# A change to a kernel

A Trainium2 kernel in raw Bass. Each change is traced through the code before it is run; then its result is given, and at the end why.

## The inputs

From the reference program:

~~~python
D_MODEL = 1024
BATCH = 1
SEQ = 256
DEPTH = 1
CHUNK = 64
Q_BLOCK = 128
HEAD_DIM = 64
D_MIX = D_MODEL
SB_HEADS = 8
SB_WIDTH = SB_HEADS * HEAD_DIM
RW_WIDTH = D_MIX - SB_WIDTH
RW_HEADS = RW_WIDTH // HEAD_DIM
DECAY_LORA = 64
AAA_LORA = 64
GATE_LORA = 128
RW_PROJ = 3 * RW_WIDTH + DECAY_LORA + AAA_LORA + GATE_LORA
PROJ_WIDTH = 3 * SB_WIDTH + RW_PROJ
D_FF = 2816
FFN_HALF = 0.5
RMS_EPS = 1e-6
LNX_EPS = 64e-5
GRID_W = 64
CTX_LEN = 256
EPS = 1e-6
N_HEADS = 8
HEAD_DIM_2 = D_MODEL // 16
QK_W = N_HEADS * 2 * HEAD_DIM_2
V_W = N_HEADS * 2 * HEAD_DIM_2
ATTN_SCALE = HEAD_DIM_2 ** -0.5
ROT_FREQS = HEAD_DIM_2 // 4
ROPE_BASE = 10000.0
LAMBDA_STD = 0.1
F_GROUPS = 4
F_GROUP_DIM = D_MODEL // 8
F_W = F_GROUPS * F_GROUP_DIM
Q_OFF = 0
K_OFF = Q_OFF + QK_W
V_OFF = K_OFF + QK_W
F_OFF = V_OFF + V_W
GA_OFF = F_OFF + F_W
GF_OFF = GA_OFF + D_MODEL
PROJ_W = GF_OFF + D_MODEL
N_GROUPS = 4
EXPERTS_PER_GROUP = 4
N_EXPERTS = N_GROUPS * EXPERTS_PER_GROUP
def setup_inputs(seed=0):
    out = dict(first_inputs(seed))
    for name, value in second_inputs(seed + 1).items():
        if name != "x":
            out[name + "_2"] = value
    return out
def setup_inputs(seed=0):
    import zlib
    import numpy as np
    out = dict(_drawn_inputs(seed))
    spreads = {}
    factors = {'sb_q_norm': 3.624,
     'sb_k_norm': 3.914,
     'rw_w2': 5.597,
     'rw_a0': 3.681,
     'rw_k_k': 4.615,
     'rw_k_a': 3.308,
     'rw_ln_w': 3.91,
     'rw_ln_b': 8.0,
     'norm_ffn2': 3.319,
     'b_mod_2': 3.524,
     'norm1_g_2': 8.0,
     'norm2_g_2': 6.545,
     'lam_q1_2': 64.0,
     'lam_k1_2': 64.0,
     'lam_q2_2': 5.192,
     'lam_k2_2': 4.702,
     'subln_g_2': 8.0,
     'b_router_group_2': 8.0,
     'b_router_expert_2': 8.0,
     'final_g_2': 8.106}
    for name, (base, spread) in spreads.items():
        noise = np.random.default_rng([zlib.crc32(name.encode()), seed]).standard_normal(out[name].shape)
        drawn = base * np.exp(spread * noise) if base else spread * noise
        out[name] = __import__('jax').numpy.asarray(drawn.astype(out[name].dtype))
    for name, factor in factors.items():
        out[name] = (out[name] * factor).astype(out[name].dtype)
    return out
~~~

## The kernel

This version passes the check below. Parts that the changes do not touch are left out, as marked.

~~~python
from contextlib import ExitStack
import numpy as np
import concourse.bass as bass
from concourse import mybir
P = 128
F32 = mybir.dt.float32
F32R = mybir.dt.float32r
U32 = mybir.dt.uint32
ACT = mybir.ActivationFunctionType
ALU = mybir.AluOpType
AX_X = mybir.AxisListType.X
T = 256
# ... lines 13 to 17 left out
HD = 64
# ... lines 19 to 116 left out
def build(nc, a, out):
    ctx = ExitStack()
    with ctx:
# ... lines 120 to 163 left out
        for group, events in shared.items():
            count = 0
            for name, n in events:
                base[name] = (group, count)
                count += n
        def S(name):
            group = base.get(name, (name, 0))[0]
            if group not in sems:
                sems[group] = ctx.enter_context(nc.semaphore(group))
            return sems[group]
        def W(name, n):
            before = base.get(name, (name, 0))[1]
            return S(name), n + before if before else n
        def sb(name, shape):
            return ctx.enter_context(nc.sbuf_tensor(name, shape, F32))
# ... lines 179 to 192 left out
        ps = ctx.enter_context(nc.psum_tensor("ps", [P, 8, 512], F32))
# ... lines 194 to 324 left out
        def blocks_of(ap, level, odd):
            return ap.rearrange("p (b two n) -> p b two n", two=2, n=2 ** level)[:, :, odd, :]
        def blocks_of_8(ap, level, odd):
            return ap.rearrange("p i (b two n) -> p i b two n", two=2, n=2 ** level)[:, :, :, odd, :]
# ... lines 329 to 345 left out
        f_t, four_t = tiles(14), tiles(14)
# ... lines 347 to 355 left out
        four_hi, four_lo = (AR(j).rearrange("p (k n) -> p k n", k=4) for j in (13, 14))
# ... lines 357 to 536 left out
        def _(pool):
# ... lines 538 to 552 left out
            for level in range(6):
                if level == 1:
                    pool.wait_ge(*W("gram_k", 4))
                for t in range(TT):
                    if level >= 2:
                        pool.wait_ge(*W("inv_x", 2 * (level - 2) + t + 1))
                        pool.wait_ge(*W("tt_added", 2 * (level - 2) + t + 1))
                    s8 = slice(8 * t, 8 * t + 8)
                    pool.tensor_tensor(level_a[level % 2][:, s8, :], ab_t[:, s8, :],
                                       C("levels")[:, level * CH:(level + 1) * CH].unsqueeze(1).broadcast_to(
# ... lines 563 to 574 left out
        def _(pe):
# ... lines 576 to 579 left out
            def mm(out_, lhsT, rhs, start=True, stop=True, group=False):
                return pe.matmul(out_, lhsT, rhs, start=start, stop=stop, skip_group_check=group)
# ... lines 582 to 600 left out
            def outward(tag, bank, w_hi_, w_lo_, by, low_half=None):
                for k0 in range(0, KT, by):
                    ks = range(k0, k0 + by)
                    f_of = lambda w, k, f: w[:, k, f * P:(f + 1) * P]
                    out_ = lambda f: ps[:, bank, f * T:(f + 1) * T]
                    for k in ks:
                        pe.wait_ge(*W(tag + "_hi", k + 1))
                        for f in range(2):
                            mm(out_(f), f_of(w_hi_, k, f), h_hi[:, k, :], start=k == 0 and f == 0, stop=False, group=True)
                    if low_half is not None:
                        pe.wait_ge(*low_half[k0 // by])
                    for k in ks:
                        for f in range(2):
                            mm(out_(f), f_of(w_lo_, k, f), h_hi[:, k, :], start=False, stop=False, group=True)
                    for k in ks:
                        pe.wait_ge(*W(tag + "_lo", k + 1))
                        for f in range(2):
                            m = mm(out_(f), f_of(w_hi_, k, f), h_lo[:, k, :], start=False, stop=k == KT - 1, group=True)
# ... lines 619 to 622 left out
            def mm3(out_, w, h, start=True, stop=True, group=False):
                for i, j in ((0, 0), (1, 0), (0, 1)):
                    m = pe.matmul(out_, w[i], h[j], start=start and i + j == 0, stop=stop and j == 1,
                                  skip_group_check=group)
                return m
            def ffn(n0, tag):
                def half(n, bank, it, first=False):
# ... lines 630 to 651 left out
                    for f in range(2):
                        for k in range(KT):
                            m = mm3(ps[:, bank, f * T:(f + 1) * T],
# ... lines 655 to 657 left out
                def down(i, it=None):
# ... lines 659 to 663 left out
                    for f, t, hs_ in last_first(i == FFC - 1, range(2)):
                        for h in hs_:
                            m = mm3(ps[:, 4 + 2 * t + h, :],
                                    [z[:, i % 2, f, t * P:(t + 1) * P] for z in (hid_hi, hid_lo)],
                                    [w[:, f, h * 512:(h + 1) * 512] for w in (hi_rows(n), lo_rows(n))],
                                    start=i == 0 and f == 0, stop=i == FFC - 1 and f == 1, group=True)
# ... lines 670 to 691 left out
            def out_rows(n0, c, fs=range(2)):
                weight(n0 + c)
                for f, t, hs_ in last_first(c == 3, fs):
                    lhs = mix[c // 2][:, 2 * (c % 2) + f, :]
                    for h in hs_:
                        m = mm(ps[:, 4 + 2 * t + h, :], lhs[:, t * P:(t + 1) * P],
                               rows(n0 + c)[:, f, h * 512:(h + 1) * 512],
                               start=c == 0 and f == 0, stop=c == 3 and f == 1, group=True)
# ... lines 700 to 703 left out
            def mod_part(i):
                vec_, part = divmod(i, 4)
                weight(N_WMOD + i)
                if i == 0:
                    pe.wait_ge(*W("c_padded", 2))
                    pe.wait_ge(*W("gram_k_masked", 8))
                if i == 16:
                    pe.wait_ge(*W("mod_kept", 1))
                w = slot(N_WMOD + i).rearrange("p (k n) -> p k n", k=2)
                at_ = 256 * (vec_ % 2)
                for k in range(2):
                    for j in range(4):
                        m = mm(ps[32 * j:32 * j + 32, 6 + vec_ // 2 % 2, at_:at_ + 256], c_pad[:, 2 * part + k, :],
                               w[:, k, 256 * j:256 * j + 256], start=part == 0 and k == 0,
                               stop=part == 3 and k == 1, group=True)
                m.then_inc(S("w_used"), 1)
# ... lines 720 to 745 left out
            def project(j, token_major=False):
# ... lines 747 to 756 left out
                for f in range(2):
                    for k in range(KT):
                        if token_major:
                            m = mm3(ps[:, j % 4, f * 256:(f + 1) * 256],
                                    [z[:, k, f * P:(f + 1) * P] for z in (h_hi, h_lo)], [z[:, k, :] for z in w],
                                    start=k == 0, stop=k == KT - 1)
                        else:
                            m = mm3(ps[:, j % 4, f * T:(f + 1) * T], [z[:, k, f * P:(f + 1) * P] for z in w],
# ... lines 765 to 837 left out
            def sb_scores(p):
# ... lines 839 to 841 left out
                for h in range(2):
                    rows_ = slice(h * HD, (h + 1) * HD)
                    mm(z_a[:, g, h, q, :], kn[rows_, p, 0:P], q_sb[rows_, p, :], start=q == 0, group=True)
                for h in range(2):
                    rows_ = slice(h * HD, (h + 1) * HD)
                    m = mm(z_b[:, h, p, :], kn[rows_, p, P:T], q_sb[rows_, p, P:T], start=p == 0, group=True)
                m.then_inc(S("sb_z"), 1)
            def sb_sums_a(g):
                pe.wait_ge(*W("sb_sp", 2 * g + 1))
                for q in range(2):
                    for h in range(2):
                        mm(z_a[:, g, h, q, :], C("neg_tri"), sb_a[:, g, h, q, :], start=False, group=True)
            def sb_sums_b(g):
                pe.wait_ge(*(W("sb_expo", 2) if g else W("sb_sp", 2)))
                for q in range(2):
                    for h in range(2):
                        sp_ = sb_b[:, h, 2 * g + q, :]
                        mm(z_a[:, g, h, q, P:T], C("neg_ones"), sp_, start=False, group=True)
                        m = mm(z_b[:, h, 2 * g + q, :], C("neg_tri"), sp_, start=False, group=True)
                m.then_inc(S("sb_sum"), 1)
            def sb_values(g):
                for q in range(2):
                    p = 2 * g + q
                    pe.wait_ge(*W("sb_att", 2 * g + 2))
                    for h in range(2):
                        o = ps[h * HD:(h + 1) * HD, 2 + g, q * T:(q + 1) * T]
                        v_ = v_sb[:, :, (2 * p + h) * HD:(2 * p + h + 1) * HD]
                        mm(o, v_[:, 0, :], sb_a[:, g, h, q, :], group=True)
                        m = mm(o[:, P:T], v_[:, 1, :], sb_b[:, h, p, :], start=False, group=True)
                m.then_inc(S("sb_o"), 1)
            def inv(level, t, what):
                if what == "x":
                    pe.wait_ge(*W("level_a", 2 * level + t + 1))
                    if level:
                        pe.wait_ge(*W("t_added", 2 * level + t - 1))
                for h in range(8):
                    i = 8 * t + h
                    w, r, bank = {"x": (level_a[level % 2], inv_t, t if level else 7), "t": (inv_tt, inv_x, 4 + t),
                                  "tt": (inv_x, inv_tt, 4 + t)}[what]
                    for q in range(2):
                        half = slice(q * CH, (q + 1) * CH)
                        if what == "x":
                            m = mm(ps[half, bank, h * CH:(h + 1) * CH], w[half, i, :], r[half, i, :])
                        else:
                            m = mm(ps[half, bank, h * CH // 2:(h + 1) * CH // 2], w[half, i, :],
                                   blocks_of(r[half, i, :], level, int(what == "tt")))
                m.then_inc(S("inv_" + what), 1)
            for p in range(4):
                sb_scores(p)
            for i in range(4):
                mod_part(i)
            pe.wait_ge(*W("inv_init", 2))
            inv(0, 0, "x")
            mod_part(4)
            mod_part(5)
            pe.wait_ge(*W("t_added", 1))
            inv(0, 1, "x")
            mod_part(6)
            sb_sums_a(0)
            sb_sums_b(0)
            mod_part(7)
            sb_sums_a(1)
            sb_sums_b(1)
            sb_values(0)
            pe.wait_ge(*W("sb_expo", 4))
            inv(1, 0, "x")
            sb_values(1)
            inv(1, 1, "x")
            pe.wait_ge(*W("sbo_sq", 2))
            four(4, lambda o, k: mm(o, head_mean, sq[:, k, :]), "sbo_ms")
            mod_part(8)
            mod_part(9)
            pe.wait_ge(*W("sbo_root", 1))
            for level in range(1, 6):
# ... lines 916 to 923 stand in the diff
                    inv(level, t, "t" if level < 5 else "tt")
            for c in range(NCH):
                t, base = c // 2, (c % 2) * CH
                rows_ = slice(base, base + CH)
                pe.wait_ge(*W("tt_added", 12))
                if c:
                    pe.wait_ge(*W("state", c))
                for h in range(8):
                    o = ps[rows_, 0, h * CH:(h + 1) * CH]
                    if c:
# ... lines 934 to 946 stand in the diff
                if c < NCH - 1:
                    for h in range(8):
                        o = ps[(h % 2) * HD:(h % 2 + 1) * HD, 4, (h // 2) * HD:(h // 2 + 1) * HD]
                        mm(o, b_tok[:, t, h * HD:(h + 1) * HD], u_z[:, c % 2, h * HD:(h + 1) * HD], stop=False)
                        m = mm(o, k_tok[:, t, h * HD:(h + 1) * HD], vz[:, c % 2, t, h * HD:(h + 1) * HD],
                               start=False)
                    m.then_inc(S("rec_state"), 1)
                if c >= 2:
                    pe.wait_ge(*W("y_kept", c - 1))
                for h in range(8):
                    o = ps[(h % 2) * HD:(h % 2 + 1) * HD, 2 + c % 2, (h // 2) * CH:(h // 2 + 1) * CH]
                    if c:
                        mm(o, state[:, c % 2, h // 2, :], arz[:, h % 2, h // 2, c, 1, :], stop=False)
                    mm(o, u_z[:, c % 2, h * HD:(h + 1) * HD], rb_t[:, 8 * t + h, :], start=c == 0, stop=False)
                    m = mm(o, vz[:, c % 2, t, h * HD:(h + 1) * HD], rk_t[:, 8 * t + h, :], start=False)
                m.then_inc(S("rec_y"), 1)
            pe.wait_ge(*W("y_kept", 4))
            four(0, lambda o, k: mm(o, head_mean, y_rw[:, k, :]), "y_mean")
            pe.wait_ge(*W("mod_kept", 3))
            pe.wait_ge(*W("sb_out", 4))
            out_rows(N_WOUT, 0, (0,))
            pe.wait_ge(*W("y_sq", 2))
            four(2, lambda o, k: mm(o, head_mean, sq[:, k, :]), "y_var")
            out_rows(N_WOUT, 0, (1,))
            out_rows(N_WOUT, 1)
            mod_turned()
            pe.wait_ge(*W("rw_out", 1))
            out_rows(N_WOUT, 2)
            out_rows(N_WOUT, 3)
            pe.wait_ge(*W("mod_cols", 3))
            pe.wait_ge(*W("y_root", 1))
            turn_apart("n3")
            ffn(N_FFN2, "f2")
            def product(j, group):
                n = N_WIN2 + j
                split_weight(n)
                if j >= 4:
                    pe.wait_ge(*W("ctx_copied", 3))
                    pe.wait_ge(*W("w2_copied", j - 1))
                b0 = 6 if j == 3 else 2 * (j % 2)
                if group == "v":
                    for t in range(4):
                        for k in range(KT):
                            m = mm3(ps[:, b0 + t // 2, (t % 2) * 256:(t % 2 + 1) * 256],
                                    [z[:, t // 2, k, (t % 2) * P:(t % 2 + 1) * P] for z in (both_hi, both_lo)],
                                    [hi_cols(n)[:, k, :], lo_cols(n)[:, k, :]], start=k == 0, stop=k == KT - 1)
                else:
                    for f in range(2):
                        for k in range(KT):
                            if group == "k":
                                o = ps[:, b0 + f, :]
                                h = [z[:, :, k, :] for z in (both_hi, both_lo)]
                            else:
                                o = ps[:, b0, f * T:(f + 1) * T]
                                h = [z[:, 1, k, :] for z in (both_hi, both_lo)]
                            m = mm3(o, [w[:, k, f * P:(f + 1) * P] for w in (hi_cols(n), lo_cols(n))], h,
                                    start=k == 0, stop=k == KT - 1)
                m.then_inc(S("w_used"), 1)
            def keys(j, c, sem):
                n = N_WIN2 + j
                split_weight(n)
                for f in range(2):
                    for k in range(KT):
                        m = mm3(ps[:, (3 if c else 0) + j, f * T:(f + 1) * T],
# ... lines 1011 to 1033 left out
            def gate(h, f):
# ... lines 1035 to 1038 left out
                for k in range(KT):
                    m = mm3(ps[:, 0, f * T:(f + 1) * T],
# ... lines 1041 to 1049 left out
                for t in range(TT):
                    pe.wait_ge(*W("att_a", 2 * h + t + 1))
                    if h:
                        pe.wait_ge(*W("att_t", 2 * (h - 1) + t + 1))
                    for k in range(4):
                        m = pe.transpose(ps[:, 2 + t, k * P:(k + 1) * P], att[h % 2][:, t, k * P:(k + 1) * P], ident)
                    m.then_inc(S("att_turned"), 1)
            def values(h):
                pe.wait_ge(*W("att_t", 2 * h + 2))
                pe.wait_ge(*W("lam_exp", 1))
                if h:
                    pe.wait_ge(*W("heads_kept", h))
                for t in range(TT):
                    for k in range(4):
                        m = mm(ps[:, 1, t * P:(t + 1) * P], att_t[h % 2][:, k, t * P:(t + 1) * P],
                               v_all[:, k, h * P:(h + 1) * P], start=k == 0, stop=k == 3)
                m.then_inc(S("att_o"), 1)
            for h in range(8):
                if h + 1 < 8:
                    scores(h + 1)
                gate(h, 0)
                if h:
                    values(h - 1)
                weights_by_key(h)
                gate(h, 1)
            values(7)
            pe.wait_ge(*W("w2_copied", 14))
            pe.wait_ge(*W("att_t", 16))
            for t in (1, 0):
                if t == 0:
                    pe.wait_ge(*W("w2_copied", 22))
                    pe.wait_ge(*W("heads_kept", 8))
                for g in range(4):
                    m = mm(ps[:, 2 * t + g // 2, (g % 2) * T:(g % 2 + 1) * T], f_t[:, g, t * P:(t + 1) * P],
                           C("dft_d"))
                    if g % 2:
                        m.then_inc(S("dft_1"), 1)
            def turn_heads(j):
                pe.wait_ge(*W("heads_scaled", j + 1))
                for h in range(2 * j, 2 * j + 2):
                    for t in range(TT):
                        m = pe.transpose(ps[:, 4 + j, (h % 2) * T + t * P:(h % 2) * T + (t + 1) * P],
                                         heads[:, t, h, :], ident)
                m.then_inc(S("heads_turned"), 1)
            pe.wait_ge(*W("att_p", 32))
            turn_heads(0)
            turn_heads(1)
            pe.wait_ge(*W("dft_mid", 4))
            dft_n = C("dft_n").rearrange("p (t c n) -> p t c n", t=TT, c=2)
            for g in range(4):
                for t in range(TT):
                    for c in range(2):
                        m = mm(ps[:, g // 2, (g % 2) * T:(g % 2 + 1) * T], dft_mid[:, t, g, c * P:(c + 1) * P],
                               dft_n[:, t, c, :], start=t == 0 and c == 0, stop=t == 1 and c == 1)
                if g % 2:
# ... lines 1105 to 1119 stand in the diff
                split_weight(n)
                for f in range(2):
                    for k in range(KT):
                        if c == 0 and f == 0:
                            pe.wait_ge(*W("heads_lo", k // 2 + 1))
                        m = mm3(ps[:, 4 + c, f * T:(f + 1) * T],
                                [w[:, k, f * P:(f + 1) * P] for w in (hi_cols(n), lo_cols(n))],
                                [heads_hi[:, k, :], heads_lo[:, k, :]], start=k == 0, stop=k == KT - 1)
                m.then_inc(S("w_used"), 1)
            for c in range(4):
                n = N_O2 + c
                split_weight(n)
                pe.wait_ge(*W("y_mix_lo", c + 1))
                for f, t in [(f, t) for t in range(TT) for f in range(2)] if c == 3 else [
                        (f, t) for f in range(2) for t in range(TT)]:
                    for h in range(2):
                        m = mm3(ps[:, 2 * t + h, :],
                                [y[:, 2 * c + f, t * P:(t + 1) * P] for y in (y_mix_hi, y_mix_lo)],
                                [w[:, f, h * 512:(h + 1) * 512] for w in (hi_rows(n), lo_rows(n))],
                                start=c == 0 and f == 0, stop=c == 3 and f == 1, group=True)
                    if c == 3 and (f, t) == (1, 0):
                        m.then_inc(S("row_part"), 1)
                        pe.wait_ge(*W("route_shift", 1))
                        mm(ps[:, 7, 0:20], ones, shift_sum).then_inc(S("route_bias"), 1)
                m.then_inc(S("w_used"), 1)
            for t in range(TT):
                for c in range(2):
                    pe.wait_ge(*W("x4_done", 2 * t + c + 1))
                    if t == 1 and c == 1:
                        pe.wait_ge(*W("route_c0", 1))
                    quarter = x[:, t, c * 512:(c + 1) * 512].rearrange("q (p k) -> q k p", k=4)
                    for k in range(4):
                        m = pe.transpose(ps[:, 4 + 2 * t + c, k * P:(k + 1) * P], quarter[:, k, :], ident)
                    m.then_inc(S("n5_turned"), 1)
            pe.wait_ge(*W("route_w", 1))
            for t in range(TT):
                pe.wait_ge(*(W("n5_cols_v", 2) if t else W("n5_cols_a", 2)))
                for c in range(2):
                    for g in range(4):
                        m = mm(ps[32 * g:32 * g + 32, 2 * t, 0:P], w_gain[:, 4 * c + g, :],
                               x4_t[:, 4 * c + g, t * P:(t + 1) * P], start=c == 0, stop=c == 1, group=True)
                m.then_inc(S("logits_t"), 1)
            for t in range(TT):
                pe.wait_ge(*(W("logits_kept_v", 1) if t else W("logits_kept_a", 1)))
                m = mm(ps[:, 1, 32 * t:32 * t + 20], logits_t[:, t * P:(t + 1) * P], C("fold")[:, 0:20])
            m.then_inc(S("logits"), 1)
            pe.wait_ge(*W("x4_done", 4))
            for t in range(TT):
                for h in range(2):
                    m = mm(ps[:, 4 + 2 * t + h, :], ident, x[:, t, h * 512:(h + 1) * 512], stop=False, group=True)
            m.then_inc(S("gathered"), 1)
            pe.wait_ge(*W("chosen", 1))
            before = C("causal")[:, 0:P]
            sel = rt(4).rearrange("p (t e) -> p t e", t=TT)
            mm(ps[:, 1, 0:32], before, rt(4), stop=False)
# ... lines 1175 to 1177 left out
            def scatter(n, h, sem=None):
                for t in range(TT):
                    for j, y in enumerate((y_hi, y_lo)):
                        if t == 0:
                            pe.wait_ge(*W(("y_hi", "y_lo")[j], n(h + 1, 2)))
                        m = mm(ps[:, 4 + 2 * t + h, :], pick_t[:, t, :], y[:, h, :], start=False, stop=False,
                               group=True)
# ... lines 1185 to 1190 left out
            def gather_two(ks):
                for k in ks:
# ... lines 1193 to 1210 left out
            def turn(pair, u):
                n = lambda a, per=1: nth(a, pair, u, per)
                for w in range(2):
                    for c in range(2):
# ... lines 1215 to 1220 left out
                        for k in range(4):
                            for e in range(2):
                                m = mm(ps[e * SLOTS:(e + 1) * SLOTS, w, :],
                                       h_sel[:, 4 * c + k, 1 - u, e * SLOTS:(e + 1) * SLOTS], two[e][k],
                                       start=c == 0 and k == 0, stop=c == 1 and k == 3, group=True)
# ... lines 1226 to 1258 left out
                for c in range(2):
# ... lines 1260 to 1262 left out
                    for f, h in (((0, 0), (0, 1), (1, 0), (1, 1)), ((0, 0), (1, 0), (0, 1), (1, 1)))[c]:
                        for e in range(2):
                            m = mm(ps[e * SLOTS:(e + 1) * SLOTS, 2 + h, :],
                                   hs_t[:, 2 * c + f, e * SLOTS:(e + 1) * SLOTS],
                                   two[e][f][:, h * 512:(h + 1) * 512], start=c == 0 and f == 0,
                                   stop=c == 1 and f == 1, group=True)
# ... lines 1269 to 1283 left out
        def _(act):
# ... lines 1285 to 1315 left out
            def norm_cols_hi(tag, gain, ks=range(KT)):
                for k in ks:
# ... lines 1318 to 1453 left out
                f(b_tok[:, t, :], ps[:, 4 + t, :], ACT.Copy).then_inc(S("b_tok"), 1)
            copy_out(11)
            act.wait_ge(*W("k_ms", 2))
            f(sb_sq_k, banks(6), ACT.Sqrt, bias=EPS_COL).then_inc(S("k_root"), 1)
            copy_out(12)
            act.wait_ge(*W("arz", 4))
            for t in range(TT):
                act.wait_ge(*W("k_turned", t + 1))
                f(k_tok[:, t, :], ps[:, 6 + t, :], ACT.Copy).then_inc(S("k_tok"), 1)
            bias_at = ROW_AT["b_mod_2"][0]
            gate_rows = a["rows"][:, bias_at:bias_at + 6 * D].rearrange("o (g v n) -> o g v n", g=2, v=3)
            for j in range(4):
                act.dma_start(gate_bias[32 * j:32 * j + 1, :, :],
                              gate_rows[:, :, 2, 256 * j:256 * (j + 1)]).then_inc(S("gate_bias"), 16)
            def sb_exp(j, part):
                f(part, part, ACT.Exp, scale=-1.0).then_inc(S("sb_exp"), 1)
            def sb_log(j, part):
                act.wait_ge(*W("sb_exp", j + 1))
                f(part, part, ACT.Ln, bias=1.0).then_inc(S("sb_ln"), 1)
            def sb_weights(g):
                for j, part in enumerate((sb_a[:, g], sb_b[:, :, 2 * g:2 * g + 2, :])):
                    act.wait_ge(*W("sb_expo", 2 * g + j + 1))
                    f(part, part, ACT.Exp).then_inc(S("sb_att"), 1)
            def keep_mod(b):
                act.wait_ge(*W("w_used", N_WMOD + 8 * (b + 1)))
                f(mod_rows[:, 512 * b:512 * (b + 1)], ps[:, 6 + b % 2, :], ACT.Copy).then_inc(S("mod_kept"), 1)
            act.wait_ge(*W("sb_z", 2))
            f(sb_a[:, 0], z_a[:, 0], ACT.Abs).then_inc(S("sb_abs"), 1)
            act.wait_ge(*W("sb_abs", 1))
            sb_exp(0, sb_a[:, 0])
            act.wait_ge(*W("sb_z", 4))
            f(sb_b, z_b, ACT.Abs).then_inc(S("sb_abs"), 1)
            act.wait_ge(*W("sb_abs", 2))
            sb_exp(1, sb_b)
            act.wait_ge(*W("sb_size", 1))
            sb_exp(2, sb_a[:, 1])
            sb_log(0, sb_a[:, 0])
            sb_log(1, sb_b)
            sb_log(2, sb_a[:, 1])
            sb_weights(0)
            sb_weights(1)
            for j in range(2):
                act.wait_ge(*W("sb_o", j + 1))
                f(sq[:, 2 * j:2 * j + 2, :], ps[:, 2 + j, :].rearrange("p (f n) -> p f n", f=2),
                  ACT.Square).then_inc(S("sbo_sq"), 1)
            f(mix[0], banks(2), ACT.Copy).then_inc(S("sb_kept"), 1)
            keep_mod(0)
            for level in range(1, 6):
                if level == 2:
                    act.wait_ge(*W("sbo_ms", 2))
                    f(kn, banks(4), ACT.Sqrt, bias=EPS_COL).then_inc(S("sbo_root"), 1)
                for t in range(TT):
                    i = 2 * level + t
                    act.wait_ge(*W("inv_x", i + 1))
                    if level > 1:
# ... lines 1509 to 1515 stand in the diff
                act.wait_ge(*W("u_zero", 1))
                f(rhs_z[rows_, c % 2, :], ps[rows_, 0, :], ACT.Copy).then_inc(S("rhs_kept"), 1)
# ... lines 1518 to 1523 stand in the diff
                f(sq[:, 2 * j:2 * j + 2, :], y_c[:, 2 * j:2 * j + 2, :], ACT.Square).then_inc(S("y_sq"), 1)
            act.wait_ge(*W("y_var", 2))
            f(y_n, banks(2), ACT.Sqrt, bias=LNX_COL).then_inc(S("y_root"), 1)
            for t in range(TT):
                act.dma_start(ctx_x[:, t, :], a["ctx_2"][t * P:(t + 1) * P, :]).then_inc(S(f"ctx_in{t}"), 16)
            for n in range(HI_RING):
                split(N_FFN2 + n)
            act.wait_ge(*W("gates_biased", 4))
            for j in range(4):
                gates = mod_rows.rearrange("p (v n) -> p v n", n=256)[32 * j:32 * j + 1, 2:6:3, :]
                act.dma_start(gate_row[:, :, 256 * j:256 * (j + 1)], gates).then_inc(S("gates_out"), 16)
            act.wait_ge(*W("gates_out", 64))
            act.dma_start(gb[:, :, :], gate_row[0].partition_broadcast(P)).then_inc(S("gates_kept"), 16)
            norm("n3")
            norm_cols_hi("n3", lambda k: V("norm_ffn2", k))
            for t in range(TT):
                act.wait_ge(*W(f"ctx_in{t}", 16))
                f(A(23 + t), ctx_x[:, t, :], ACT.Square, accum_out=small[:, 22 + t:23 + t]).then_inc(S("ctx_ss"), 1)
                act.wait_ge(*W("ctx_ss", t + 1))
                f(small[:, 24 + t:25 + t], small[:, 22 + t:23 + t], ACT.Sqrt, scale=1.0 / D,
                  bias=EPS_COL).then_inc(S("ctx_root"), 1)
            def mod(j, k):
                return modc[:, 8 * j + k:8 * j + k + 1]
            def ctx_columns():
                act.wait_ge(*W("mod_cols", 3))
                act.wait_ge(*W("ctx_turned", 4))
                for k in range(4, 8):
                    f(ctx_h[:, k, :], ps[:, 4 + k // 2, (k % 2) * T:(k % 2 + 1) * T], ACT.Identity,
                      scale=mod(5, k), bias=mod(4, k)).then_inc(S("ctx_cols_a"), 1)
                act.wait_ge(*W("ctx_cols_v", 4))
                act.wait_ge(*W("ctx_cols_a", 4))
                f(both_hi[:, 0], ctx_h, ACT.Copy).then_inc(S("ctx_high"), 1)
            def ctx_keys(j):
                act.wait_ge(*W("ctx_part", j + 1))
                f(k_all[:, 2 * j:2 * j + 2, 0:T], ps[:, j, :].rearrange("p (f n) -> p f n", f=2), ACT.Copy).then_inc(
                    S("ctx_copied"), 1)
            ffn(N_FFN2, "f2")
            for n in range(HI_RING):
                split(N_WIN2 + n)
            fetch(ACT.Sqrt)
            norm("n4")
            ctx_keys(0)
            norm_cols("n4", lambda k: mod(1, k), lambda k: mod(0, k), 4)
            act.wait_ge(*W("n4_cols_v", 4))
            act.wait_ge(*W("n4_cols_a", 4))
            f(both_hi[:, 1], hall[:, 1], ACT.Copy).then_inc(S("n4_high"), 1)
            ctx_keys(1)
            ctx_keys(2)
            halves = lambda b: ps[:, b, :].rearrange("p (f n) -> p f n", f=2)
            def keep_product(j):
                act.wait_ge(*W("w_used", N_WIN2 + j + 1))
                b0 = 2 * (j % 2) if j < 14 else 0
                if j == 3:
                    b0 = 6
# ... lines 1578 to 1653 left out
            for g in range(2):
# ... lines 1655 to 1659 left out
                f(four_hi[:, 2 * g:2 * g + 2, :], four_t[:, 2 * g:2 * g + 2, :], ACT.Copy).then_inc(S("four_hi"), 1)
# ... lines 1661 to 1709 left out
            def select(ks):
                for k in ks:
# ... lines 1712 to 1755 left out
        def _(v):
# ... lines 1757 to 1772 left out
            def norm_cols_lo(tag, gain, ks=range(KT)):
                for k in ks:
# ... lines 1775 to 1833 left out
            for g in range(2):
                half_ = slice(g * P, (g + 1) * P)
                tt(lo_cols(n)[:, :, half_], raw_cols(n)[:, :, half_], hi_cols(n)[:, :, half_], ALU.subtract).then_inc(
# ... lines 1837 to 1841 left out
            def mod_columns():
                for q, r, j, gain in ((0, 0, 0, None), (0, 1, 4, None), (1, 0, 1, "norm1_g_2"),
# ... lines 1844 to 1851 left out
                    else:
                        for h in range(2):
                            half_ = slice(h * HD, (h + 1) * HD)
                            turned = ps[half_, 1, 16 * (q - 2):16 * (q - 1)].rearrange(
                                "p (k c h) -> p c k h", k=4, c=2)[:, :, :, h]
                            two = lambda m: m.rearrange("p (c k) -> p c k", c=2)
                            m = tt(two(c_[half_]), turned, two(vec[half_, at_b:at_b + 8]), ALU.add)
# ... lines 1859 to 1994 left out
            for level in range(1, 6):
                for t in range(TT):
                    i = 2 * level + t
                    s8 = slice(8 * t, 8 * t + 8)
                    update = ps[:, 4 + t, 0:256].rearrange("p (i b n) -> p i b n", i=8, n=2 ** level)
                    if level < 5:
                        v.wait_ge(*W("inv_t", i - 1))
                        cols = blocks_of_8(inv_t[:, s8, :], level, 0)
# ... lines 2003 to 2005 left out
                    else:
                        v.wait_ge(*W("inv_tt", t + 1))
                        cols = blocks_of_8(inv_tt[:, s8, :], level, 1)
# ... lines 2009 to 2091 left out
                    v.wait_ge(*W("roped_k", j + 1))
                    v.sem_inc(S("roped"), 1)
                else:
                    tt(q_all[:, 2 * (j - 4):2 * (j - 4) + 2, :], rope_raw[g], rope_sh[g], ALU.add).then_inc(
                        S("roped_q"), 1)
                    v.wait_ge(*W("roped_q", j - 3))
                    v.sem_inc(S("roped"), 1)
            for j in range(10, 15):
                split(N_WIN2 + j)
            def row_max(n):
                t = n % 2
                v.wait_ge(*W("att_s", n + 1))
                mx = small[:, 46 + 2 * t:48 + 2 * t]
                link(v.tensor_reduce(mx, ps[:, 4 + 2 * t:6 + 2 * t, :], AX_X, ALU.max))
                ts(small[:, 28 + 2 * t:30 + 2 * t], mx, -HD ** -0.5, None, ALU.mult).then_inc(S("att_max"), 1)
            def combine(n):
                h, t = n // 2, n % 2
                s_ = small[:, 36 + 2 * (n % 4):38 + 2 * (n % 4)]
                v.wait_ge(*W("att_p", 2 * n + 2))
                link(v.reciprocal(s_, s_))
                tt(s_[:, 1:2], s_[:, 1:2], small[:, 45:46], ALU.mult).then_inc(S("att_r"), 1)
                if n >= 4:
                    v.wait_ge(*W("att_turned", n - 3))
                o = att[h % 2][:, t, :]
                link(ts(o, probs[n % 4][:, 0, :], s_[:, 0:1], None, ALU.mult))
                v.wait_ge(*W("att_r", n + 1))
                stt(o, probs[n % 4][:, 1, :], s_[:, 1:2], o, ALU.mult, ALU.add).then_inc(S("att_a"), 1)
            row_max(0)
            row_max(1)
            v.wait_ge(*W("lam_exp", 1))
            link(tt(small[:, 45:46], small[:, 33:34], small[:, 32:33], ALU.subtract))
            link(ts(small[:, 45:46], small[:, 45:46], -LAM_INIT, None, ALU.add))
            split(N_GATES + 1)
            for n in range(16):
                combine(n)
                if n + 2 < 16:
                    row_max(n + 2)
                if n % 2 and 1 <= n // 2 < 7:
                    split(N_GATES + n // 2 + 1)
            def four_rest(g):
                v.wait_ge(*W("four_hi", g + 1))
                tt(four_lo[:, 2 * g:2 * g + 2, :], four_t[:, 2 * g:2 * g + 2, :], four_hi[:, 2 * g:2 * g + 2, :],
                   ALU.subtract).then_inc(S("four_lo"), 1)
            def heads_low(j):
                v.wait_ge(*W("heads_hi", j + 1))
                stt(heads_lo[:, 2 * j:2 * j + 2, :], ps[:, 4 + j, :].rearrange("p (f n) -> p f n", f=2), small[:, 44:45],
                    heads_hi[:, 2 * j:2 * j + 2, :], ALU.mult, ALU.subtract).then_inc(S("heads_lo"), 1)
            v.wait_ge(*W("heads_root", 1))
            link(v.reciprocal(heads_rms, heads_rms))
            by_head = heads_rms.rearrange("p (t h) -> p t h", t=TT)
            for j in range(4):
                pair = heads[:, :, 2 * j:2 * j + 2, :]
                tt(pair, pair, by_head[:, :, 2 * j:2 * j + 2].unsqueeze(3).broadcast_to([P, TT, 2, P]),
                   ALU.mult).then_inc(S("heads_scaled"), 1)
            v.wait_ge(*W("head_gain", 1))
# ... lines 2147 to 2154 stand in the diff
            split(N_AO)
            v.wait_ge(*W("gates_sig", 2))
            for c in range(2):
                v.wait_ge(*W("w_used", N_FO + c + 1))
                tt(y_mix[:, 4 * c:4 * c + 4, :], gf[:, 4 * c:4 * c + 4, :], banks(2 * c), ALU.mult).then_inc(
                    S("y_four"), 1)
            v.wait_ge(*W("gates_kept", 16))
            def gate_rows(c):
                n = N_O2 + c
                v.wait_ge(*W(f"w_in_slot{n % RING}", 16 * (n // RING + 1)))
                tt(rows(n), rows(n), gb[:, 0, :].unsqueeze(1).broadcast_to([P, 2, D]), ALU.mult).then_inc(
                    S("o2_gained"), 1)
            split(N_AO + 1)
            split(N_AO + 2)
            gate_rows(0)
            for c in range(4):
                s2 = slice(2 * c, 2 * c + 2)
                if c == 0:
                    split(N_AO + 3)
                v.wait_ge(*W("w_used", N_AO + c + 1))
                link(tt(ga[:, s2, :], ga[:, s2, :], ps[:, 4 + c, :].rearrange("p (f n) -> p f n", f=2), ALU.mult))
                tt(y_mix[:, s2, :], y_mix[:, s2, :], ga[:, s2, :], ALU.add).then_inc(S("y_mix"), 1)
                if c < 3:
                    gate_rows(c + 1)
                split(N_O2 + c)
                v.wait_ge(*W("y_mix_hi", c + 1))
                tt(y_mix_lo[:, s2, :], y_mix[:, s2, :], y_mix_hi[:, s2, :], ALU.subtract).then_inc(
                    S("y_mix_lo"), 1)
            v.wait_ge(*W("route_in", 80))
            v.wait_ge(*W("w_zero", 1))
            of_mod = lambda j: modc[:, 8 * j:8 * j + 8].unsqueeze(2).broadcast_to([P, KT, 20])
            tt(w_gain[:, :, 0:20], w_route, of_mod(3), ALU.mult).then_inc(S("route_w"), 1)
            link(tt(w_shift, w_route, of_mod(2), ALU.mult))
            link(v.tensor_reduce(shift_sum, w_shift.rearrange("p k n -> p n k"), AX_X, ALU.add))
            tt(shift_sum[0:1, :], shift_sum[0:1, :], row_f[:, 1024:1044], ALU.add).then_inc(S("route_shift"), 1)
            for t in range(TT):
                v.wait_ge(*(W("w_used", N_O2 + 4) if t else W("row_part", 7)))
                for h in range(2):
                    s = slice(h * 512, (h + 1) * 512)
                    tt(x[:, t, s], ps[:, 2 * t + h, :], x[:, t, s], ALU.add).then_inc(S("x4_done"), 1)
            for c in range(2):
                v.wait_ge(*W("n5_turned", 3 + c))
                v.tensor_copy(x4_t[:, 4 * c:4 * c + 4, P:2 * P],
                              ps[:, 6 + c, :].rearrange("p (k n) -> p k n", k=4)).then_inc(S("n5_cols_v"), 1)
            for t in range(TT):
                v.wait_ge(*W("n5_root", t + 1))
                v.reciprocal(rstd[:, t:t + 1], rstd[:, t:t + 1]).then_inc(S("n5_inv"), 1)
            v.wait_ge(*W("logits_t", 2))
            v.tensor_copy(logits_t[:, P:2 * P], ps[:, 2, 0:P]).then_inc(S("logits_kept_v"), 1)
            r16 = lambda j: rt(j).rearrange("p (t e) -> p t e", t=TT)
            r4 = lambda j: rt(j, 8).rearrange("p (t e) -> p t e", t=TT)
            r1 = lambda j: rt(j, 2)
            b16 = lambda m: m.unsqueeze(2).broadcast_to([P, TT, 16])
            b4 = lambda m: m.unsqueeze(2).broadcast_to([P, TT, 4])
            rev16 = C("rev").unsqueeze(1).broadcast_to([P, TT, 16])
# ... lines 2210 to 2292 left out
            def select(ks):
                for k in ks:
# ... lines 2295 to 2396 left out
~~~

## The check

Each version is built for the chip and then run in the instruction-level simulator with its race detector on. The run must end, and the outputs must be finite and agree with the reference within bounds. A version can fail by a data race, a semaphore race, a deadlock, NaN or inf, wrong values, a read of memory that it has not written, or a refusal by the build. The simulator fills memory that was never written with NaN and refuses most reads of bytes that still belong to an earlier tile.

## Change 1, to the kernel above

~~~diff
--- before.py
+++ after.py
@@ -916,8 +916,6 @@
                 if level > 1:
                     for t in range(TT):
                         inv(level, t, "x")
-                    for i in ((10, 11), (12,), (13,), (14, 15))[level - 2]:
-                        mod_part(i)
                 for t in range(TT):
                     pe.wait_ge(*W("x_kept", 2 * level + t - 1))
                     pe.wait_ge(*W("tt_added", 2 * level + t - 1))
@@ -934,13 +932,15 @@
                         mm(o, arz[:, h % 2, h // 2, c, 0, :], state[:, c % 2, h // 2, :], stop=False)
                     m = mm(o, ak_t[:, 8 * t + h, :], vz[:, c % 2, t, h * HD:(h + 1) * HD], start=c == 0)
                 m.then_inc(S("rec_rhs"), 1)
-                mod_part(16 + 2 * c)
+                for i in (10 + 4 * c, 11 + 4 * c) if c < 3 else (22,):
+                    mod_part(i)
                 pe.wait_ge(*W("rhs_kept", c + 1))
                 for h in range(8):
                     m = mm(ps[rows_, 1, h * CH:(h + 1) * CH], inv_tt[:, 8 * t + h, :],
                            rhs_z[:, c % 2, h * HD:(h + 1) * HD])
                 m.then_inc(S("rec_u"), 1)
-                mod_part(17 + 2 * c)
+                for i in (12 + 4 * c, 13 + 4 * c) if c < 3 else (23,):
+                    mod_part(i)
                 pe.wait_ge(*W("u_kept", c + 1))
                 if c == 0:
                     pe.wait_ge(*W("sb_kept", 1))
@@ -1105,15 +1105,16 @@
                     m.then_inc(S("dft_2"), 1)
             turn_heads(2)
             turn_heads(3)
-            pe.wait_ge(*W("four_lo", 2))
             for c in range(2):
                 split_weight(N_FO + c)
                 w = [z.rearrange("p (k n) -> p k n", k=4) for z in (hi(N_FO + c), lo(N_FO + c))]
-                for m_ in range(4):
-                    for k in range(4):
-                        m = mm3(ps[:, 2 * c + m_ // 2, (m_ % 2) * T:(m_ % 2 + 1) * T],
-                                [z[:, k, m_ * P:(m_ + 1) * P] for z in w], [four_hi[:, k, :], four_lo[:, k, :]],
-                                start=k == 0, stop=k == 3)
+                for g in range(2):
+                    pe.wait_ge(*W("four_lo", 2 if c else g + 1))
+                    for m_ in range(4):
+                        for k in (2 * g, 2 * g + 1):
+                            m = mm3(ps[:, 2 * c + m_ // 2, (m_ % 2) * T:(m_ % 2 + 1) * T],
+                                    [z[:, k, m_ * P:(m_ + 1) * P] for z in w], [four_hi[:, k, :], four_lo[:, k, :]],
+                                    start=k == 0, stop=k == 3, group=True)
                 m.then_inc(S("w_used"), 1)
             for c in range(4):
                 n = N_AO + c
@@ -1509,7 +1510,6 @@
                         act.wait_ge(*W("inv_t", i - 3))
                     f(inv_x[:, 8 * t:8 * t + 8, :], ps[:, t, :].rearrange("p (i n) -> p i n", n=CH),
                       ACT.Copy).then_inc(S("x_kept"), 1)
-            keep_mod(1)
             for c in range(NCH):
                 rows_ = slice((c % 2) * CH, (c % 2 + 1) * CH)
                 act.wait_ge(*W("rec_rhs", c + 1))
@@ -1518,6 +1518,8 @@
                 act.wait_ge(*W("rec_y", c + 1))
                 f(y_rw[:, :, c * CH:(c + 1) * CH], ps[:, 2 + c % 2, 0:256].rearrange("p (k n) -> p k n", k=4),
                   ACT.Copy).then_inc(S("y_kept"), 1)
+                if c == 1:
+                    keep_mod(1)
             keep_mod(2)
             for j in range(2):
                 act.wait_ge(*W("y_centred", j + 1))
@@ -2147,8 +2149,8 @@
             split(N_FO)
             heads_low(0)
             heads_low(1)
+            four_rest(0)
             split(N_FO + 1)
-            four_rest(0)
             four_rest(1)
             heads_low(2)
             heads_low(3)
~~~

### Trace

1. Hunks in the diff's order.
 - PE, level loop: `mod_part` 10 to 15 leave levels 2 to 5.
 - PE, recurrence: `mod_part` 10 to 23 are spread over c = 0..3 (weights `N_WMOD + i`, banks 6 and 7, `w_used`).
 - PE, `N_FO` product: one wait on `four_lo` 2 becomes a wait per half. The loops become c, g, m_, k (banks 0 to 3, two 256-column halves each), with `group=True`.
 - ACT: `keep_mod(1)` moves from before the recurrence to after the c == 1 copy (bank 7, `mod_kept`).
 - DVE: `four_rest(0)` moves ahead of `split(N_FO + 1)`.

2. Is every part still run once and in order? Parts 0 to 9 stand earlier. c=0 gives 10, 11, then 12, 13. c=1 gives 14, 15, then 16, 17. c=2 gives 18, 19, then 20, 21. c=3 gives 22, then 23. That is 24 parts in ascending order, so the value of `w_used` at each part is unchanged, and `weight(N_WMOD + i)` consumes the ring in the same sequence. The load queue's own waits are left out.

3. Do the postponed parts collide in PSUM? `vec_` = i // 4, bank `6 + vec_ // 2 % 2`. Parts 8 to 15 are vec 2 and 3, bank 7, columns 0 and 256. Parts 16 to 23 are vec 4 and 5, bank 6. The recurrence uses banks 0, 1, 2, 3 and 4. `inv` uses bank 7 only for `"x"` at level 0, which is issued before part 8. No printed PE write lands between the parts of one vector in its bank. `start=part == 0 and k == 0` for vec 3 clears bank 7's bits after vec 2's four parts have ended, so nothing is added to vec 2 later.

4. Can moving `keep_mod(1)` hang? It waits for `w_used` at `N_WMOD + 16`, reached by part 15.
 - At c=1 PE issues `rec_rhs` 2, then 14, 15, then waits `rhs_kept` 2. ACT supplies that before its wait on `rec_y` 2 and before `keep_mod(1)`.
 - Part 16 waits `mod_kept` 1, which `keep_mod(0)` gives before the level loop.
 - At c=2 PE may wait `rhs_kept` 3, behind `keep_mod(1)` on ACT, but part 15 is long issued by then. `y_kept` 1 and 2, wanted at c=2 and c=3, stand before `keep_mod(1)`.
 - `keep_mod(2)` still waits 24 parts and `mod_kept` 3 still follows.
 No cycle shows. The copy reads bank 7 after part 15's completion, while parts 16 and 17 write bank 6, so no bank is shared either.

5. DVE order: `four_rest(0)` needs `four_hi` 1, given in ACT's `for g in range(2)` loop. Could that loop need DVE's lo split of `N_FO + 1`? The lines around it, and `split` itself, are left out. PE reaches `dft_2` after `turn_heads(1)` and `dft_mid` 4, neither of which names that split; `heads_scaled` 1 to 4 are given earlier on DVE. The printed lines give no cycle.

6. PE waits: at c=0, g=0 the operands are `four_hi` and `four_lo` for k = 0, 1, exactly the half `four_rest(0)` writes. At g=1, k = 2, 3 are covered by `four_lo` 2. At c=1 both passes wait 2. The reads of SBUF are covered.

7. The writes of PSUM are a separate question. At c=0, g=0, m_=2 the output is `ps[:, 2 * c + m_ // 2, ...]`, bank 1, after `four_lo` 1 only. The second DFT put its groups 2 and 3 in `ps[:, g // 2, ...]`, also bank 1. The old wait for `four_lo` 2 came after everything that `four_hi` 2 depends on, hence presumably after the reader of bank 1. The new wait covers half 0 alone. If the left-out ACT lines copy bank 1 in iteration g=1, that read and this matmul are unordered. The reader's lines are left out, so this remains a possible race, not a shown one.

8. Now the accumulation at c=0, bank 0. `mm3` passes `start=start and i + j == 0`, so k=0's first matmul starts.
 - g=0, m_=0: k=0 starts, clears the bits of bank 0, writes columns 0 to 255 and sets their bits; the other two products and k=1's three add.
 - g=0, m_=1: k=0 starts again, in the same bank, columns 256 to 511. The Trainium skill's PSUM page states that a starting matmul clears the written bits over the whole 2 KiB bank, on the quadrants it writes, not only over its own columns. All 128 partitions are written, so columns 0 to 255 keep their data but lose their bits. Then k=1 adds to columns 256 to 511.
 - g=1, m_=0: k=2 has start false. Its first matmul finds clear bits in columns 0 to 255 and overwrites. The sum over k=0 and 1 is gone. The remaining products and k=3 add onto the replacement.
 - g=1, m_=1: its bits are still set, so k=2, 3 add properly.

9. Did the old order meet this? There k ran 0 to 3 to the end for m_=0 before m_=1 started, so the cleared bits were never consulted again. The new order leaves two groups open in one bank. The Trainium skill names this very case: the second start makes the first group's next matmul overwrite, without an error. `group=True` becomes `skip_group_check`, which also takes away the group check; it does not alter the bits. Elsewhere, interleaved halves use `start=k == 0 and f == 0`, as in `outward`.

10. Extent: m_=2 loses the same in bank 1, and at c=1 banks 2 and 3 lose theirs for m_=0 and 2. Four of eight feature blocks hold only k = 2, 3. DVE reads them in `tt(y_mix[:, 4 * c:4 * c + 4, :], gf[...], banks(2 * c), ALU.mult)`, and `y_mix` feeds the `N_O2` product, `x` and the routing. Half of the Fourier contribution's input is missing in half of its features, far beyond rounding. All values stay finite, and every byte read has been written.

11. Weighing: the lost partial sums happen on every schedule, from printed lines alone. The bank 1 overlap of step 7 is a serious rival that would be reported as a data race, but it hangs on unseen lines. The `mod_part` and `keep_mod` moves close. The forecast is a run that ends with finite but wrong outputs.

Verdict before the run: it gives wrong values (chance of passing: 3 in 100).

### Result

The version failed with a data race.

~~~text
PsumBankConflict: PSUM bank conflict (core 0): PE WRITE(ps) and the earlier Activation READ(ps) both use PSUM bank 1, partitions 0-31, and nothing orders them: the earlier instruction is Activation instruction #402 and engine PE is only synchronized with Activation instructions through #401.
Prior Instruction I-7998 : ACT Activation wait:S[pe_tail]>=6 out=[dt.float32@arena_set+14848:[[27648, 128], [1, 512]]] in=[dt.float32@ps_set+512:[[4096, 128], [1, 512]], 0, 1, 0] func=ActivationFunctionType.Copy  update:S[four_t]++1
Current Instruction I-6358 :  PE Matmult out=[dt.float32@ps_set+512:[[4096, 128], [1, 256]]] in=[dt.float32r@arena_r_53_set+13312:[[27648, 128], [1, 256]], dt.float32r@arena_r_53_set+256:[[27648, 128], [1, 128]]] start_tensor_calc=True stop_tensor_calc=False tile_size=(128, 128) tile_position=(0, 0) 
~~~

## Trying a fix

Step 7 found this race: I-6358 is `m_` = 2 at c = 0, g = 0; I-7998, Activation #402, is the bank 1 reader with `four_t`. Waiting `four_hi` 2 at that product likely covers it. Steps 8 to 10's lost sums need one start per bank.

~~~diff
--- before.py
+++ after.py
@@ -1112,8 +1112,10 @@
                     pe.wait_ge(*W("four_lo", 2 if c else g + 1))
                     for m_ in range(4):
+                        if c == 0 and g == 0 and m_ == 2:
+                            pe.wait_ge(*W("four_hi", 2))
                         for k in (2 * g, 2 * g + 1):
                             m = mm3(ps[:, 2 * c + m_ // 2, (m_ % 2) * T:(m_ % 2 + 1) * T],
                                     [z[:, k, m_ * P:(m_ + 1) * P] for z in w], [four_hi[:, k, :], four_lo[:, k, :]],
-                                    start=k == 0, stop=k == 3, group=True)
+                                    start=k == 0 and m_ % 2 == 0, stop=k == 3, group=True)
                 m.then_inc(S("w_used"), 1)
             for c in range(4):
~~~

The bank 1 copy feeds `four_hi` 2, so the wait orders it before `m_` = 2; `dft_2` is already issued by then, so no cycle shows. One start per bank clears both halves, and the odd half's first product overwrites. The risk is the left-out ACT loop: the copy's order before `four_hi` 2 is inferred, as is any other reader of bank 1. Wrong values behind the race should be cured too. Chance of passing: 91 in 100.

The patched version passed the check.

The pass confirms that the two edits together satisfy the order check and the comparison; neither was tested alone, and the patched version was not run on a chip. The patch cures both faults. That the bank 1 copy is ordered before `four_hi` 2 is an inference, since those ACT lines are left out. It gives up part of the overlap: in the first pass, `m_` = 2 and 3 now wait for ACT's second half, though not for `four_lo` 2.

## Why change 1 failed

The rule is in the message and in the Trainium skill's PSUM page: two engines that use one bank and quadrant must be ordered, whichever columns they touch. Before the change, `pe.wait_ge(*W("four_lo", 2))` stood ahead of every `N_FO` product. `four_rest(1)` waits `four_hi` 2, so that one wait on operands also protected the bank. Unordered, the chip can raise PSUM_COLLISION and return wrong data (not run), so the harm is real if the two overlap.

The second fault has its rule on the same page: a start clears the written bits of the whole bank on the quadrants it writes, so two sums open in one bank and quadrant can have at most one start, on the first product issued there.

The trace in hindsight. Step 7 holds; step 11 and its verdict fell short. Step 7 found the exact bank and the exact missing cover, then left it as "a possible race, not a shown one", and step 11 ranked it below the lost sums. What was not weighed is that the checker objects to missing order, whatever the timing, and meets this matmul before any output is compared. Printed code pointed there: the ACT loop copies `four_t[:, 2 * g:2 * g + 2, :]` to `four_hi`, the second DFT puts groups 2 and 3 in bank 1, and `four_rest(0)` gives `four_lo` 1 without the second half. The instruction that evacuates bank 1 was not printed, but its half of the chain was.

Steps 8 to 10 agree with the PSUM page. The failing run stopped before any comparison of outputs, and the patched version removes both faults at once, so no run showed the wrong values alone. Step 5 left the DVE reorder open; the message does not concern it, and the patched version passes with it in place.

To carry over. When one wait for a whole result is split into waits per half, list every PSUM bank written under the weaker wait and check that its last reader or writer on another engine is covered, beside checking that the operands read are ready.
